# A change to a kernel

A Trainium2 kernel in raw Bass. Each change is traced through the code before it is run; then its result is given, and at the end why.

## The inputs

From the reference program:

~~~python
D_MODEL = 1024
BATCH = 1
SEQ = 512
DEPTH = 2
GRID_W = 64
CTX_LEN = 256
N_EVEN = (DEPTH + 1) // 2
N_ODD = DEPTH // 2
FOURIER_GROUPS = 4
FOURIER_DIM = 128
FOURIER_WIDTH = FOURIER_GROUPS * FOURIER_DIM
NA_HEADS = 8
NA_HEAD_DIM = 64
NA_WIDTH = NA_HEADS * NA_HEAD_DIM
NA_KH_MAX = 8
NA_KW = 16
AB_IN = FOURIER_WIDTH + 3 * NA_WIDTH
AB_OUT = FOURIER_WIDTH + NA_WIDTH
DIFF_HEADS = 8
DIFF_HEAD_DIM = 64
DIFF_V_DIM = 2 * DIFF_HEAD_DIM
DIFF_QK_WIDTH = DIFF_HEADS * 2 * DIFF_HEAD_DIM
DIFF_V_WIDTH = DIFF_HEADS * DIFF_V_DIM
ROPE_THETA = 10000.0
Q_BLOCK = 128
MLP_HIDDEN = 4 * D_MODEL
NORM_EPS = 1e-6
SUBLN_EPS = 1e-5
NEG_INF = -1e30
kernel_name = 'hybrid_fourier_natten_diffattn_dit'
_drawn_inputs = setup_inputs
def setup_inputs(seed: int = 0) -> dict:
    key = jax.random.key(seed)
    ks = jax.random.split(key, 22)
    D = D_MODEL
    def nrm(k, shape, scale):
        return jax.random.normal(k, shape, jnp.float32) * scale
    return {
        'x': nrm(ks[0], (BATCH, SEQ, D), 1.0),
        'c': nrm(ks[1], (BATCH, D), 1.0),
        'ctx': nrm(ks[2], (BATCH, CTX_LEN, D), 1.0),
        'c_ctx': nrm(ks[3], (D,), 1.0),
        'w_mod': nrm(ks[4], (DEPTH, D, 6 * D), 0.5 * D ** -0.5),
        'b_mod': nrm(ks[5], (DEPTH, 6 * D), 0.02),
        'norm_mix_g': 1.0 + nrm(ks[6], (DEPTH, D), 0.02),
        'norm_mlp_g': 1.0 + nrm(ks[7], (DEPTH, D), 0.02),
        'w_mlp_in': nrm(ks[8], (DEPTH, D, MLP_HIDDEN), D ** -0.5),
        'w_mlp_out': nrm(ks[9], (DEPTH, MLP_HIDDEN, D), MLP_HIDDEN ** -0.5),
        'w_in_ab': nrm(ks[10], (N_EVEN, D, AB_IN), D ** -0.5),
        'w_out_ab': nrm(ks[11], (N_EVEN, AB_OUT, D), AB_OUT ** -0.5),
        'na_rpb': nrm(ks[12], (N_EVEN, NA_HEADS, 2 * NA_KH_MAX - 1, 2 * NA_KW - 1), 0.1),
        'w_qkv_diff': nrm(ks[13], (N_ODD, D, 2 * DIFF_QK_WIDTH + DIFF_V_WIDTH), D ** -0.5),
        'w_out_diff': nrm(ks[14], (N_ODD, DIFF_V_WIDTH, D), DIFF_V_WIDTH ** -0.5),
        'diff_lq1': nrm(ks[15], (N_ODD, DIFF_HEAD_DIM), 0.1),
        'diff_lk1': nrm(ks[16], (N_ODD, DIFF_HEAD_DIM), 0.1),
        'diff_lq2': nrm(ks[17], (N_ODD, DIFF_HEAD_DIM), 0.1),
        'diff_lk2': nrm(ks[18], (N_ODD, DIFF_HEAD_DIM), 0.1),
        'diff_subln_g': 1.0 + nrm(ks[19], (N_ODD, DIFF_V_DIM), 0.02),
        'final_norm_g': 1.0 + nrm(ks[20], (D,), 0.02),
    }
def setup_inputs(seed=0):
    import zlib
    import numpy as np
    out = dict(_drawn_inputs(seed))
    spreads = {}
    factors = {'norm_mix_g': 8.0,
     'norm_mlp_g': 4.524,
     'na_rpb': 8.0,
     'diff_lq1': 6.785,
     'diff_lk1': 8.0,
     'diff_lq2': 7.208,
     'diff_lk2': 200.0,
     'diff_subln_g': 200.0,
     'final_norm_g': 25.963}
    for name, (base, spread) in spreads.items():
        noise = np.random.default_rng([zlib.crc32(name.encode()), seed]).standard_normal(out[name].shape)
        drawn = base * np.exp(spread * noise) if base else spread * noise
        out[name] = jnp.asarray(drawn.astype(out[name].dtype))
    for name, factor in factors.items():
        out[name] = (out[name] * factor).astype(out[name].dtype)
    return out
~~~

## The kernel

This version passes the check below. Parts that the changes do not touch are left out, as marked.

~~~python
from contextlib import ExitStack, contextmanager
import numpy as np
import concourse.bass as bass
from concourse import mybir
F32 = mybir.dt.float32
F32R = mybir.dt.float32r
ALU = mybir.AluOpType
ACT = mybir.ActivationFunctionType
AX = mybir.AxisListType
P = 128
D = 1024
KT = D // P
LAT, CTX = 512, 256
TOK = LAT + CTX
NT = TOK // P
ROWS, COLS = 8, 64
HEADS, HD = 8, 64
# ... lines 18 to 21 left out
STAGES = [("f", 4), ("q0", 4), ("k0", 4), ("dft", 5), ("v0", 4), ("out0", 8), ("mlp0", 64),
          ("k1", 8), ("q1", 8), ("v1", 8), ("out1", 8), ("mlp1", 64)]
FIRST, UNITS = {}, 0
for _name, _n in STAGES:
    FIRST[_name] = UNITS
    UNITS += _n
SLOTS = 4
AHEAD = 3
WINDOW = [0, 64, 192, 256]
VARIANT = [0, 1, 1, 2]
PE_MODS = 12
RING = 4
MOD_AT = {4 * j: (j, range(0, 4)) for j in range(3)}
MOD_AT |= {4 * j + 1: (j, range(4, 8)) for j in range(3)}
# ... lines 36 to 41 stand in the diff
        self.eng, self.sem, self.n = eng, sem, 0
    def wait(self, ins):
        ins.then_inc(self.sem, 1)
        self.n = self.n + 1
        self.eng.wait_ge(self.sem, self.n)
    @contextmanager
    def loop(self, count, per):
        base = self.n
# ... lines 50 to 53 left out
def build(nc, t):
    ctx = ExitStack()
    with ctx:
# ... lines 57 to 83 left out
        ones_r = const("ones", [P, P], F32R)
# ... lines 85 to 91 left out
        stat = const("stat", [P, 64])
# ... lines 93 to 97 left out
        lam_t = const("lam_t", [P, 8])
# ... lines 99 to 114 left out
        diag = at("diag", [P, NT, P], F32, scr + size(5, TOK))
# ... lines 116 to 155 left out
        q1 = at("q1", [P, HEADS, LAT], F32, rest)
        k1 = at("k1", [P, HEADS, TOK], F32, rest + size(HEADS, LAT))
        v1 = at("v1", [P, NT, D], F32, rest + size(HEADS, LAT + TOK))
# ... lines 159 to 163 left out
        aqh = [at(f"aqh{p}", [P, LAT], F32R, pair_at[p]) for p in range(2)]
        aql = [at(f"aql{p}", [P, LAT], F32R, pair_at[p] + size(LAT)) for p in range(2)]
        akh = [at(f"akh{p}", [P, TOK], F32R, pair_at[p] + size(2, LAT)) for p in range(2)]
        akl = [at(f"akl{p}", [P, TOK], F32R, pair_at[p] + size(2, LAT) + size(TOK)) for p in range(2)]
        turn_at = a_at + size(4, LAT + TOK)
        aturn = [at(f"aturn{p}", [P, NT, 256], F32, turn_at + p * size(NT, 256)) for p in range(2)]
        o_raw = at("o_raw", [P, HEADS, LAT], F32, turn_at + 2 * size(NT, 256))
        assert turn_at + 2 * size(NT, 256) + size(HEADS, LAT) <= raw_at
        aprob = at("aprob", [P, 3, 2, TOK], F32, cs_at)
        l_at = cs_at + size(6, TOK)
        l_first = at("l_first", [P, 4 * HEADS], F32, l_at)
# ... lines 175 to 180 left out
        osq = [at(f"osq{i}", [P, LAT], F32, sq_at[i]) for i in range(HEADS)]
# ... lines 182 to 186 left out
        ps = ctx.enter_context(nc.psum_tensor("ps", [P, 8, 512], F32))
        ones = ones_r[:].bitcast(F32)
        def sem(name):
            return ctx.enter_context(nc.semaphore(name))
# ... lines 191 to 194 left out
        oneh_in = sem("oneh_in")
        hi_made = sem("hi_made")
        lo_made = sem("lo_made")
        unit_done = sem("unit_done")
# ... lines 199 to 255 left out
        pv_made = sem("pv_made")
        ident_ok = sem("ident_ok")
        bh_made = sem("bh_made")
        bl_made = sem("bl_made")
        oh_made = sem("oh_made")
        od_made = sem("od_made")
        ol_made = sem("ol_made")
        rope_read = sem("rope_read")
# ... lines 264 to 271 stand in the diff
        s1 = sem("s1")
        m1 = sem("m1")
        e1 = sem("e1")
        c1 = sem("c1")
        a1 = sem("a1")
        tr1 = sem("tr1")
        th1 = sem("th1")
        pv1 = sem("pv1")
        o1 = sem("o1")
        sub_sq = sem("sub_sq")
        sub_mm = sem("sub_mm")
        sub_sqrt = sem("sub_sqrt")
# ... lines 284 to 296 left out
            if m < 4:
                return m % 3, 16 * (m // 3 + 1)
            return (2, 16 * (m // 2)) if m % 2 == 0 else (3, 16 * ((m - 3) // 2))
        def mod_chunk(b, j):
            return 12 + b if j == 0 else 15 + j + 2 * b
        def mod_banks(m):
            return (m % 2, 2 + m % 2) if m < 4 else (4 + m % 2, 6 + m % 2)
        def keys(t_):
# ... lines 305 to 313 stand in the diff
            m = 12 * layer + 2 * chunk + k // 4
            return mods[:, m, v, k % 4:k % 4 + 1]
        def xa(layer, b, i):
            return 40 * layer + 8 + 8 * b + i
        def ha(layer, b, i):
            return 32 * layer + 8 * b + i
        both = ((0, 0, LAT), (1, LAT, CTX))
        V_BANK = [0, 1, 2, 3, 6, 7]
        NORM_TOK = [TOK, TOK, TOK, LAT, LAT]
        PAIRS = LAT // 256
        def parts(n):
            return [(xl, 0, slice(0, LAT))] + ([(xc, 1, slice(LAT, TOK))] if n == TOK else [])
        ADDED = {1: 0, 2: 32, 3: 40, 4: 72}
        def part(i, j):
            if i < 3:
                return (xl, 0, slice(0, LAT), slice(0, LAT)) if j == 0 else (xc, 1, slice(0, CTX), slice(LAT, TOK))
            half = slice(256 * j, 256 * j + 256)
# ... lines 331 to 335 left out
        def _(sp):
# ... lines 337 to 339 left out
            def load_half_mod(m):
                i = mod_slot(m)[0]
                for j in range(2):
                    sl = slice(4 * j, 4 * j + 4)
                    sp.dma_start(mod_w[i][:, sl], t["w_mod"][m][:, sl]).then_inc(big_in[i][j], 16)
# ... lines 345 to 351 left out
            def load_unit(u, s, first=False):
                if not first:
# ... lines 354 to 372 left out
            sp.wait_ge(unit_done, FIRST["v0"] + 1)
# ... lines 374 to 395 left out
            def mlp_loads(layer, b, mod):
                for i in range(16):
                    u = FIRST[f"mlp{layer}"] + i
                    load_unit(u + SLOTS + 16 * b, u % SLOTS)
                    if mod and i in MOD_AT:
                        j, ks = MOD_AT[i]
# ... lines 402 to 411 left out
            sp.wait_ge(kl1, 2)
            sp.dma_start(oneh[:], t["oneh"]).then_inc(oneh_in, 16)
            sp.wait_ge(kl1, HEADS)
            sp.dma_start(selh[:], t["selh"]).then_inc(oneh_in, 16)
# ... lines 416 to 427 left out
        def _(pool):
            def low(u, s):
                pool.wait_ge(hi_made, u + 1)
                nc.gpsimd.tensor_tensor(w_lo[:, s], raw[:, s], w_hi[:, s].bitcast(F32),
                                        op=ALU.subtract).then_inc(lo_made, 1)
# ... lines 433 to 435 left out
            def norm(i):
                pool.wait_ge(h_made, KT * i + 1)
                for k in range(1, KT):
                    pool.wait_ge(hh_made, KT * i + k + 1)
                    nc.gpsimd.tensor_tensor(h_lo[:, k, 0:NORM_TOK[i]], tmp_b[:, k % 2, 0:NORM_TOK[i]],
                                            h_hi[:, k, 0:NORM_TOK[i]].bitcast(F32),
                                            op=ALU.subtract).then_inc(h_made, 1)
# ... lines 443 to 454 left out
            def bias_masked(hp):
                pool.wait_ge(bias_in[hp % 2], 32 * (hp // 2 + 1))
                for i in range(2):
                    bv = bias[:, hp % 2, i].rearrange("p v (c r) -> p v c r", r=ROWS)
                    for v in range(3):
                        ins = nc.gpsimd.tensor_tensor(bv[:, v], mask[:, v].unsqueeze(2).broadcast_to([P, 32, ROWS]),
                                                      bv[:, v], op=ALU.subtract)
                ins.then_inc(bias_ok, 1)
                pool.wait_ge(bias_ok, hp + 1)
            def bias_low(hp, v):
                for i in range(2):
                    pool.wait_ge(bh_made, 6 * hp + 2 * v + i + 1)
                    nc.gpsimd.tensor_tensor(bias_lo[:, hp % 2, i, v], bias[:, hp % 2, i, v], bias_hi[i][v][:].bitcast(F32),
                                            op=ALU.subtract).then_inc(bl_made, 1)
            def heads_low(hp):
                if hp == 1:
                    pool.wait_ge(unit_done, FIRST["out0"])
                pool.wait_ge(qh_made, hp + 1)
                nc.gpsimd.tensor_tensor(q_lo[hp][:], q0[:, hp], q_hi[hp][:].bitcast(F32), op=ALU.subtract).then_inc(ql_made, 1)
                pool.wait_ge(kh_made, hp + 1)
                nc.gpsimd.tensor_tensor(k_lo[hp][:], k0[:, hp], k_hi[hp][:].bitcast(F32), op=ALU.subtract).then_inc(kl_made, 1)
            def out_low(j):
                hp, sl = j // 3, slice(256 * (j % 3), 256 * (j % 3) + 256)
                pool.wait_ge(oh_made, j + 1)
                nc.gpsimd.tensor_tensor(o0_lo[:, hp, sl], o0_raw[j % 2][:], o0_hi[:, hp, sl].bitcast(F32),
                                        op=ALU.subtract).then_inc(ol_made, 1)
# ... lines 481 to 500 left out
                    bias_low(hp + 1, 2)
            for j in range(3):
                out_low(3 * HPAIRS - 3 + j)
            lows(FIRST["out0"], FIRST["mlp0"] - 1)
            norm(1)
            lows(FIRST["mlp0"] - 1, FIRST["mlp0"])
            mlp(0)
            norm(2)
# ... lines 509 to 537 stand in the diff
            mlp(1)
        @block.scalar
        def _(act):
            def high(u, s, n):
                act.wait_ge(raw_in[s], n)
                if not isinstance(u, int) or u >= SLOTS:
                    act.wait_ge(unit_done, u - (SLOTS - 1))
                nc.scalar.activation(w_hi[:, s], raw[:, s], ACT.Copy).then_inc(hi_made, 1)
            def high_u(u):
# ... lines 547 to 549 left out
            def squares(i, m):
# ... lines 551 to 554 left out
                elif i:
                    act.wait_ge(sqp_summed[1], 2 * i)
                for x, _, cols in parts(NORM_TOK[i]):
                    ins = nc.scalar.activation(tmp_b[:, m % 2, cols], x[:, m], ACT.Square)
                ins.then_inc(sq_made, 1)
            def squares_part(i, m, j):
                x, _, cols, tok = part(i, j)
                if i and j == 0:
                    act.wait_ge(first_added, 2 * (i - 1) + m - 5)
                elif i:
                    act.wait_ge(x_added, ADDED[i] + m + 1)
                act.wait_ge(sq_summed, 6 * i + m - 1)
                nc.scalar.activation(tmp_b[:, m % 2, tok], x[:, m, cols], ACT.Square).then_inc(sqp_made[j], 1)
            def norm_root(i, j):
                c = slice(part(i, j)[3].start // P, part(i, j)[3].stop // P)
                act.wait_ge(norm_sum, 2 * i + j + 1)
                nc.scalar.activation(stat[:, 40 + c.start:40 + c.stop], ps[:, 6 + j, 0:width(c)],
                                     ACT.Sqrt, bias=eps_c[:, 0:1], scale=1.0 / D).then_inc(norm_sqrt, 1)
# ... lines 573 to 579 left out
            def norm(i):
                n = NORM_TOK[i]
                for k in range(KT):
                    if k == 0:
                        for j in range(2):
                            _, v, _, tok = part(i, j)
                            act.wait_ge(first_t if j == 0 else t_made, i + 1 if j == 0 else KT * i + 1)
                            ins = nc.scalar.activation(tmp_b[:, 0, tok], tmp_a[:, 0, tok], ACT.Identity,
                                                       scale=gs[:, i, v, 0:1], bias=gate(i // 2, 3 * (i % 2), v, 0))
# ... lines 589 to 593 left out
                    for _, v, cols in parts(n):
                        ins = nc.scalar.activation(tmp_b[:, k % 2, cols], tmp_a[:, k % 2, cols], ACT.Identity,
                                                   scale=gs[:, i, v, k:k + 1],
                                                   bias=gate(i // 2, 3 * (i % 2), v, k))
                    ins.then_inc(aff_made, 1)
            def mlp(layer):
                u0 = FIRST[f"mlp{layer}"]
                def blk(b, last):
                    for i in range(16):
# ... lines 603 to 605 left out
                        if i < 8:
                            act.wait_ge(unit_done, u + 16 * b + 1)
# ... lines 608 to 622 left out
            nc.scalar.activation(ctmp[:], cond[:], ACT.Exp, scale=-1.0).then_inc(exp_c, 1)
            act.wait_ge(lam_mm, 1)
            nc.scalar.activation(lam_t[:, 2:4], ps[:, 6, 0:2], ACT.Exp).then_inc(lam_exp, 1)
# ... lines 626 to 647 left out
            for i in range(4):
                u = FIRST["f"] + i
                high_u(u + AHEAD)
                act.wait_ge(unit_done, u + 1)
# ... lines 652 to 658 left out
            for name, dst, scale in (("q0", q0, -1.0 / 8), ("k0", k0, 1.0)):
                for i in range(4):
                    u = FIRST[name] + i
                    high_u(u + AHEAD)
                    act.wait_ge(unit_done, u + 1)
# ... lines 664 to 670 left out
            for n in range(2 * NT):
                act.wait_ge(u_mm, n + 1)
                nc.scalar.activation(u_hi[:, n // 2, 2 * (n % 2):2 * (n % 2) + 2].rearrange("p g c -> p (g c)"),
                                     ps[:, V_BANK[n % 6]], ACT.Copy).then_inc(u_hi_s, 1)
            for i in range(5):
                high_u(FIRST["dft"] + i + AHEAD)
            for g in range(4):
                act.wait_ge(unit_done, FIRST["dft"] + 4)
                nc.scalar.activation(y_hi[:, g, 0:LAT], ps[:, g], ACT.Copy).then_inc(y_hi_s, 1)
            for g in range(2):
                act.wait_ge(unit_done, FIRST["dft"] + 5)
# ... lines 682 to 685 left out
            def queries_high(hp):
                if hp == 1:
                    act.wait_ge(unit_done, FIRST["out0"])
# ... lines 689 to 697 left out
            def exps0(g, i):
# ... lines 699 to 702 left out
                nc.scalar.activation(prob0[:, c, 0:w], ps[:, c, 0:w], ACT.Exp, scale=-1.0, bias=stat[:, c:c + 1],
                                     accum_out=stat[:, 4 + c:5 + c]).then_inc(e_made, 1)
# ... lines 705 to 719 left out
            act.wait_ge(unit_done, FIRST["out0"])
            for n in range(NT):
                nc.scalar.activation(v0[:, n], ps[:, V_BANK[n]], ACT.Copy).then_inc(v0_out, 1)
            for g in range(NTILES + 5):
                hp, t_ = g // NT, g % NT
# ... lines 725 to 727 left out
                if hp + 1 < HPAIRS:
                    if t_ == 0:
                        queries_high(hp + 1)
                    elif t_ == 1:
                        bias_high(hp + 1, 0)
                    elif t_ == 2:
                        keys_high(hp + 1)
                    elif t_ < 5:
# ... lines 736 to 750 left out
            norm(2)
            high_u(FIRST["k1"] + AHEAD - 1)
            for i in range(16):
                u = FIRST["k1"] + i
                high_u(u + AHEAD)
                if i < 8:
                    act.wait_ge(unit_done, u + 1)
                    nc.scalar.activation(k1[:, i, LAT:TOK], ps[:, 2 * (u % 2) + 1, 0:CTX], ACT.Copy).then_inc(kc_out, 1)
# ... lines 759 to 766 stand in the diff
                    high_u(FIRST["v1"] + 4 * j + i + AHEAD)
                if j == 0:
                    act.wait_ge(rope_done, 1)
                else:
# ... lines 771 to 777 stand in the diff
                act.wait_ge(tr1, 2 * n + j + 1)
                if n % 2 == 0 and j == 0 and m >= 2:
                    act.wait_ge(pv1, m - 1)
                nc.scalar.activation(aturn[m % 2][:, 3 * j:3 * j + 3, P * (n % 2):P * (n % 2) + P],
                                     turn_ps.rearrange("p (c q) -> p c q", c=3), ACT.Copy).then_inc(th1, 1)
            def out_copy(m):
                act.wait_ge(pv1, m + 1)
# ... lines 785 to 813 stand in the diff
            act.wait_ge(sub_mm, 2)
            nc.scalar.activation(sub_last[:, 0], ps[0:1, 1], ACT.Sqrt, scale=1.0 / P).then_inc(sub_sqrt, 1)
            for h in range(HEADS):
                act.wait_ge(sub_t, h + 1)
                nc.scalar.activation(o1_hi[:, h], sub_x[:, h % 2], ACT.Copy, scale=subg[:, 1:2]).then_inc(sub_hi, 1)
            for i in range(8):
                u = FIRST["out1"] + i
                if i < 7:
# ... lines 822 to 829 left out
        def _(dve):
            st = Steps(dve, dsteps)
            V = nc.vector
            tt = V.tensor_tensor
            def mod_step(k, target, vs):
                dve.wait_ge(mod_in[k % RING], target)
                w = mod_ring[:, k % RING]
                for v in range(vs):
                    if k == 0:
                        ins = V.tensor_scalar(mod_acc[:, v], w, cact[:, 0, v:v + 1], None, ALU.mult)
                    else:
                        dve.wait_ge(dsteps, st.n + 1 - vs)
                        ins = V.scalar_tensor_tensor(out=mod_acc[:, v], in0=w, scalar=cact[:, k, v:v + 1],
                                                     in1=mod_acc[:, v], op0=ALU.mult, op1=ALU.add)
                    ins.then_inc(dsteps, 1)
                    st.n = st.n + 1
                dve.wait_ge(dsteps, st.n)
                dve.sem_inc(mod_used, 1)
                if k == KT - 1:
                    st.wait(V.tensor_copy(acc_hi[:, 0:vs], mod_acc[:, 0:vs]))
                    tt(acc_lo[:, 0:vs], mod_acc[:, 0:vs], acc_hi[:, 0:vs].bitcast(F32), op=ALU.subtract).then_inc(mod_summed, 1)
            def extract(b, j, vs):
                m = mod_chunk(b, j)
                dve.wait_ge(mod_rows, 3 * b + j + 1)
                idb = ident[:].unsqueeze(1).broadcast_to([P, 4, P])
                acc = mod_acc[:].rearrange("p v (c q) -> p v c q", c=4)
                for v in range(vs):
                    ins = tt(acc[:, v], ps[:, 4 + v].rearrange("p (c q) -> p c q", c=4), idb, op=ALU.mult)
                    ins.then_inc(dsteps, 1)
                    st.n = st.n + 1
                dve.wait_ge(dsteps, st.n)
                st.wait(V.tensor_reduce(modr[:, 0:vs], acc[:, 0:vs], AX.X, ALU.add))
# ... lines 862 to 865 left out
            def scales(i):
                m = 12 * (i // 2) + 2 * (1 + 3 * (i % 2))
                dve.wait_ge(mod_done, m + 2 if i < 2 else 24)
                for v in range(2 if i < 3 else 1):
                    ins = V.scalar_tensor_tensor(out=gs[:, i, v].rearrange("p (a b) -> p a b", a=2),
                                                 in0=mods[:, m:m + 2, v, :], scalar=1.0,
                                                 in1=gains[:, i].rearrange("p (a b) -> p a b", a=2),
                                                 op0=ALU.add, op1=ALU.mult)
                st.wait(ins)
            def sum_squares(i, m):
                n = NORM_TOK[i]
                dve.wait_ge(sq_made, 6 * i + m + 1)
                if m == 0:
                    V.tensor_copy(ssum[:, 0:n], tmp_b[:, 0, 0:n]).then_inc(sq_summed, 1)
# ... lines 880 to 882 left out
            def sum_part(i, m, j):
                tok = part(i, j)[3]
# ... lines 885 to 888 left out
                tt(ssum[:, tok], ssum[:, tok], tmp_b[:, m % 2, tok], op=ALU.add).then_inc(sqp_summed[j], 1)
            def norm_root(i, j):
                c0, c1 = part(i, j)[3].start // P, part(i, j)[3].stop // P
                dve.wait_ge(norm_sqrt, 2 * i + j + 1)
                st.wait(V.reciprocal(stat[:, 48 + c0:48 + c1], stat[:, 40 + c0:40 + c1]))
# ... lines 894 to 896 left out
            def add_part(i, m, j):
                x, v, cols, _ = part(i, j)
# ... lines 899 to 902 left out
                else:
                    dve.wait_ge(unit_done, u + 1)
                    dve.wait_ge(x_added, ADDED[i] + m)
                V.scalar_tensor_tensor(out=x[:, m, cols], in0=ps[:, 2 * (u % 2) + j, 0:width(cols)],
                                       scalar=gate((i - 1) // 2, 2 if i % 2 else 5, v, m), in1=x[:, m, cols],
                                       op0=ALU.mult, op1=ALU.add).then_inc(x_added if j else first_added, 1)
# ... lines 909 to 920 left out
            def norm(i):
                n = NORM_TOK[i]
                for k in range(KT + 1):
                    if k < KT:
                        if k >= 2:
                            dve.wait_ge(aff_made, KT * i + k - 1)
                        for j in range(2):
                            x, _, cols, tok = part(i, j)
# ... lines 929 to 934 left out
                    if k >= 1:
                        dve.wait_ge(aff_made, KT * i + k)
                        V.tensor_copy(h_hi[:, k - 1, 0:n], tmp_b[:, (k - 1) % 2, 0:n]).then_inc(hh_made, 1)
                    if k == 1:
                        dve.wait_ge(hh_made, KT * i + 1)
                        tt(h_lo[:, 0, 0:n], tmp_b[:, 0, 0:n], h_hi[:, 0, 0:n].bitcast(F32),
                           op=ALU.subtract).then_inc(h_made, 1)
            def add_x(layer, units, par, i, m, count):
                dve.wait_ge(unit_done, units)
# ... lines 944 to 949 left out
            def hidden(layer, b, i):
# ... lines 951 to 958 left out
                st.wait(V.tensor_copy(hid_hi[:, i, 0:n], tmp_b[:, i % 2, 0:n]))
                tt(hid_lo[:, i, 0:n], tmp_b[:, i % 2, 0:n], hid_hi[:, i, 0:n].bitcast(F32),
                   op=ALU.subtract).then_inc(hid_made, 1)
            def mlp(layer):
                u0 = FIRST[f"mlp{layer}"]
                def blk(b, last):
                    for i in range(16):
                        u = u0 + i
                        def steps():
                            j, ks = MOD_AT.get(i, (0, ()))
# ... lines 969 to 992 left out
            st.wait(V.memset(cact_wide[:], 0.0))
            st.wait(V.memset(mod_acc[:, 0, 0:P], 1.0))
            st.wait(V.tensor_copy(ones_r[:], mod_acc[:, 0, 0:P]))
            V.memset(eps_c[:, 0:1], EPS)
            st.wait(V.memset(eps_c[:, 1:2], SUB_EPS))
# ... lines 998 to 1000 left out
            tt(lam_t[0:HD, 0:2], lam[:, :, 0], lam[:, :, 1], op=ALU.mult).then_inc(lam_ok, 1)
            dve.wait_ge(exp_c, 1)
            st.wait(V.tensor_scalar(ctmp[:], ctmp[:], 1.0, None, ALU.add))
            st.wait(V.reciprocal(ctmp[:], ctmp[:]))
            st.wait(tt(cact[:], cond[:], ctmp[:], op=ALU.mult))
            V.tensor_copy(cact_wide[:, :, 0:2], cact[:]).then_inc(cact_ok, 1)
            V.tensor_reduce(group_sum[:], ident[:].rearrange("p (g v) -> p v g", g=4)[:, 0:2], AX.X, ALU.add).then_inc(group_ok, 1)
            V.tensor_scalar(subg[:, 1:2], subg[:, 0:1], 1.0 - LAM_INIT, None, ALU.mult)
            dve.wait_ge(lam_exp, 1)
            st.wait(V.scalar_tensor_tensor(out=lam_t[:, 4:5], in0=lam_t[:, 3:4], scalar=LAM_INIT,
                                           in1=lam_t[:, 2:3], op0=ALU.subtract, op1=ALU.subtract))
            def half_add(m):
                dve.wait_ge(half_turned, m + 1)
                tt(mods[:, m], ps[:, mod_banks(m)[1], 0:8].rearrange("p (c v) -> p v c", v=2),
                   b_mod[:, m].unsqueeze(1).broadcast_to([P, 2, 4]), op=ALU.add).then_inc(mod_done, 1)
# ... lines 1016 to 1028 left out
            for i in range(12):
# ... lines 1030 to 1036 left out
                if i == 4:
                    dve.wait_ge(dft_hi_s, 1)
                    tt(dft_lo[:], dft_raw[:], dft_hi[:].bitcast(F32), op=ALU.subtract).then_inc(dft_lo_s, 1)
# ... lines 1040 to 1042 left out
            for n in range(2 * NT):
                sl = slice(2 * (n % 2), 2 * (n % 2) + 2)
                dve.wait_ge(u_hi_s, n + 1)
                tt(u_lo[:, n // 2, sl].rearrange("p g c -> p (g c)"), ps[:, V_BANK[n % 6]],
                   u_hi[:, n // 2, sl].rearrange("p g c -> p (g c)").bitcast(F32), op=ALU.subtract).then_inc(u_lo_s, 1)
            scales(1)
            for g in range(4):
                dve.wait_ge(y_hi_s, g + 1)
                tt(y_lo[:, g, 0:LAT], ps[:, g], y_hi[:, g, 0:LAT].bitcast(F32), op=ALU.subtract).then_inc(y_lo_s, 1)
            for g in range(2):
                dve.wait_ge(y_hi_s, 5 + g)
                sl = slice(2 * g, 2 * g + 2)
                tt(y_lo[:, sl, LAT:TOK], ps[:, 6 + g].rearrange("p (g c) -> p g c", g=2),
                   y_hi[:, sl, LAT:TOK].bitcast(F32), op=ALU.subtract).then_inc(y_lo_s, 1)
            def least(g, i):
                dve.wait_ge(s_made, 2 * g + i + 1)
                c = 2 * (g % 2) + i
                V.tensor_reduce(stat[:, c:c + 1], ps[:, c, 0:span(g)], AX.X, ALU.min).then_inc(m_made, 1)
            def inverse(g):
# ... lines 1062 to 1065 left out
                V.reciprocal(stat[:, r:r + 2], stat[:, c:c + 2]).then_inc(r_made, 1)
            def turned(g, i):
# ... lines 1068 to 1070 left out
                V.tensor_copy(pt0[:, 2 * (g % 2) + i, 0:span(g)], ps[:, 4 + i, 0:span(g)]).then_inc(th_made, 1)
            def out_scaled(j):
                dve.wait_ge(rows_out, j + 1)
                tt(o0_raw[j % 2][:], ps[:, 6 + j % 2, 0:256], o0_raw[j % 2][:], op=ALU.mult).then_inc(od_made, 1)
# ... lines 1075 to 1098 left out
            for i in range(16):
                u = FIRST["k1"] + i
                src = ps[:, 2 * (u % 2), 0:LAT]
                dst = k1[:, i, 0:LAT] if i < 8 else q1[:, i - 8]
                f = 1.0 if i < 8 else -1.0 / 8
                dve.wait_ge(unit_done, u + 1)
                st.wait(V.stream_shuffle(rt[:, 0], src, swap))
                V.scalar_tensor_tensor(out=rt[:, 1], in0=src, scalar=f, in1=cosb[:], op0=ALU.mult,
                                       op1=ALU.mult).then_inc(rope_read, 1)
                st.wait(V.scalar_tensor_tensor(out=rt[:, 2], in0=rt[:, 0], scalar=f, in1=sinb[:], op0=ALU.mult, op1=ALU.mult))
# ... lines 1109 to 1125 stand in the diff
                                       in1=aprob[:, n % 3, 0], op0=ALU.mult, op1=ALU.add).then_inc(a1, 1)
            def eps_terms(n0, n1):
# ... lines 1128 to 1142 stand in the diff
            for h in range(HEADS + 1):
                if h == 3:
                    dve.wait_ge(sub_sqrt, 2)
                    V.reciprocal(sub_last[:, 1], sub_last[:, 0]).then_inc(sub_rec, 1)
                if h < HEADS:
                    dve.wait_ge(sub_bc, h + 1)
                    if h >= 2:
                        dve.wait_ge(sub_lo, h - 1)
                    tt(sub_x[:, h % 2], o_raw[:, h], ps[:, 4 + h % 2], op=ALU.mult).then_inc(sub_t, 1)
                if h >= 1:
                    dve.wait_ge(sub_hi, h)
                    V.scalar_tensor_tensor(out=o1_lo[:, h - 1], in0=sub_x[:, (h - 1) % 2], scalar=subg[:, 1:2],
                                           in1=o1_hi[:, h - 1].bitcast(F32), op0=ALU.mult,
                                           op1=ALU.subtract).then_inc(sub_lo, 1)
            for i in range(6):
                u = FIRST["out1"] + i
# ... lines 1159 to 1164 left out
            for j in range(2):
                cols = part(4, j)[2]
                dve.wait_ge(norm_rows, 8 + j + 1)
                for k in range(KT):
                    V.scalar_tensor_tensor(out=out_t[:, k, cols], in0=xl[:, k, cols], scalar=gains[:, 4, k:k + 1],
                                           in1=ps[:, 6 + j, 0:width(cols)], op0=ALU.mult, op1=ALU.mult
                                           ).then_inc(out_made, 1)
        @block.tensor
        def _(pe):
            mm = nc.tensor.matmul
            def three(out, a, b, start, stop, last=None):
                mm(out, a[0], b[1], start=start, stop=False)
                mm(out, a[1], b[0], start=False, stop=False)
                return mm(out, a[0], b[0], start=False, stop=stop)
            def unit(u, s, par, hi, lo, chunks, k_wait=None):
# ... lines 1180 to 1187 left out
                ins.then_inc(unit_done, 1)
            def unit_pair(u, s, par, hi, lo, chunks, second_free, k_wait):
                order = [(0, 0), (0, 1), (1, 0), (1, 1)] + [(j, k) for k in range(2, 6) for j in range(2)]
                for j, k in order + [(0, 6), (0, 7), (1, 6), (1, 7)]:
# ... lines 1192 to 1201 left out
                    if k == KT - 1:
                        ins.then_inc(unit_done, 1)
# ... lines 1204 to 1207 left out
            def mod_mm(b, j):
                pe.wait_ge(mod_done, PE_MODS + 3 * b + j)
                pe.wait_ge(mod_summed, 3 * b + j + 1)
                for v in range(MOD_VS[j]):
                    mm(ps[:, 4 + v], ones_r[:], acc_lo[:, v], start=True, stop=False)
                    ins = mm(ps[:, 4 + v], ones_r[:], acc_hi[:, v], start=False, stop=True)
                ins.then_inc(mod_rows, 1)
            def norm_sums(i, j):
                tok = part(i, j)[3]
# ... lines 1217 to 1221 left out
            def norm_spread(i, j):
                tok = part(i, j)[3]
# ... lines 1224 to 1226 left out
            def tail(i, u, hi, lo):
                def half(m, j):
                    s, tok = (u + m) % SLOTS, part(i, j)[3]
# ... lines 1230 to 1236 left out
                    ins.then_inc(unit_done if j else first_done, 1)
# ... lines 1238 to 1245 left out
            def values(u, j, start, stop, banks_free=None):
# ... lines 1247 to 1256 left out
                ins.then_inc(unit_done, 1)
# ... lines 1258 to 1290 left out
            mm(ps[:, 6, 0:2], ones[0:HD, :], lam_t[0:HD, 0:2], start=True, stop=True).then_inc(lam_mm, 1)
# ... lines 1292 to 1345 left out
            for n in range(2 * NT):
                tok = slice(P * (n // 2), P * (n // 2) + P)
# ... lines 1348 to 1354 left out
            pe.wait_ge(u_lo_s, 2 * NT)
            for i in range(4):
# ... lines 1357 to 1366 left out
                ins.then_inc(unit_done, 1)
# ... lines 1368 to 1376 left out
            ins.then_inc(unit_done, 1)
# ... lines 1378 to 1381 left out
            def scores(g):
# ... lines 1383 to 1390 left out
                tok = slice(P * t_, P * t_ + P)
# ... lines 1392 to 1398 left out
                for j, ks in enumerate(keys(t_)):
                    for n, (a, b) in enumerate(((q_lo, k_hi), (q_hi, k_lo), (q_hi, k_hi))):
                        for i in range(2):
                            ins = mm(ps[:, 2 * (g % 2) + i, 256 * j:256 * j + 256], a[hp][64 * i:64 * i + 64, tok],
                                     b[hp][64 * i:64 * i + 64, ks], start=n == 0 and (t_ >= 4 or j == 1), stop=n == 2)
                            if n == 2 and ks.stop == TOK:
# ... lines 1405 to 1413 left out
            def weigh(g):
                hp, t_, b = g // NT, g % NT, 6 + g // 2 % 2
                pe.wait_ge(th_made, 2 * g + 2)
                pe.wait_ge(r_made, g + 1)
                if g == 0:
                    pe.wait_ge(v0_out, NT)
# ... lines 1420 to 1430 left out
                for i in range(2):
                    r = 8 + 2 * (g % 4) + i
                    mm(ps[64 * i:64 * i + 64, b, 256 + c0:256 + c0 + P], stat[:, r:r + 1].broadcast_to([P, HD]), ident[:],
                       start=True, stop=True)
                for c, v in enumerate(vs):
                    for i in range(2):
                        h = 2 * hp + i
                        ins = mm(ps[64 * i:64 * i + 64, b, c0:c0 + P], v[:, HD * h:HD * h + HD],
# ... lines 1439 to 1462 left out
            unit_pair(FIRST["k1"], FIRST["k1"] % SLOTS, FIRST["k1"] % 2, *h_t, both, lambda: None, h_wait(2))
            for i in range(2, 16):
                u = FIRST["k1"] + i
                pe.wait_ge(rope_read, i - 1)
                if i < 10:
                    pe.wait_ge(kc_out, i - 1)
                unit(u, u % SLOTS, u % 2, *h_t, both if i < 8 else both[:1])
            pe.wait_ge(rope_read, 16)
            for j in range(2):
                for i in range(4):
                    values(FIRST["v1"] + 4 * j + i, i, i == 0, i == 3,
                           (lambda n: pe.wait_ge(v1_out, n + 1)) if j == 1 and i == 0 else None)
# ... lines 1475 to 1513 stand in the diff
                if last:
                    mm(ps[0:1, 1], ones[:, 0:1], osq[h][:], start=True, stop=False)
                else:
                    mm(ps[0:HEADS - 1, 0], oneh[:, h, 0:HEADS - 1], osq[h][:], start=h == 0, stop=False)
                if h >= HEADS - 2:
                    pe.wait_ge(leps_ok, 2 if last else 1)
                    le = l_eps[:].rearrange("p (h t) -> p t h", t=4)
                    for t_ in range(4):
                        tok = slice(P * t_, P * t_ + P)
                        if last:
                            ins = mm(ps[0:1, 1, tok], le[:, t_, h:], ident[:], start=False, stop=t_ == 3)
                        else:
                            ins = mm(ps[0:HEADS - 1, 0, tok], le[:, t_, 0:HEADS - 1], ident[:], start=False, stop=t_ == 3)
# ... lines 1527 to 1549 stand in the diff
                if h >= 2:
                    pe.wait_ge(sub_t, h - 1)
                if h < HEADS - 1:
                    mm(ps[:, 4 + h % 2], selh[0:HEADS - 1, h], sub_r[0:HEADS - 1, 1], start=True, stop=True).then_inc(sub_bc, 1)
                else:
                    pe.wait_ge(sub_rec, 2)
                    mm(ps[:, 4 + h % 2], ones[0:1, :], sub_last[:, 1], start=True, stop=True).then_inc(sub_bc, 1)
            def head_wait(k):
# ... lines 1558 to 1563 left out
            u = FIRST["out1"]
            unit_pair(u, u % SLOTS, u % 2, *o_t, both[:1], lambda: None, head_wait)
            for i in range(2, 6):
                u = FIRST["out1"] + i
# ... lines 1568 to 1575 left out
def _stationary(w):
    n = w.shape[1] // P
    return w.reshape(KT, P, n, P).transpose(2, 1, 0, 3).reshape(n, P, D)
def _moving(w):
    n = w.shape[1] // 512
    return w.reshape(4, 2, P, n, 512).transpose(3, 0, 2, 1, 4).reshape(4 * n, P, D)
def _mlp(w_in, w_out):
    u = []
    for b in range(HID_BLOCKS):
        u += [_stationary(w_in[:, D * b:D * b + D]), _stationary(w_out[D * b:D * b + D])]
    return u
def _dft(n, order, scale):
    a = 2 * np.pi * (np.outer(order, order) % n) / n
    return np.stack([np.cos(a), -np.sin(a)]) * scale
def _tables():
    order = _order()
    cs = _dft(LAT, order, (LAT * P) ** -0.5).reshape(2, 2, 2, P, LAT).transpose(0, 1, 3, 2, 4).reshape(4, P, D)
    cc = _dft(CTX, np.arange(CTX), (CTX * P) ** -0.5).reshape(4, P, CTX).transpose(1, 0, 2).reshape(1, P, D)
    units = np.concatenate([cs, cc]).astype(np.float32)
    a = 2 * np.pi * (np.outer(np.arange(P), np.arange(P)) % P) / P
# ... lines 1596 to 1668 left out
~~~

## The check

Each version is built for the chip and then run in the instruction-level simulator with its race detector on. The run must end, and the outputs must be finite and agree with the reference within bounds. A version can fail by a data race, a semaphore race, a deadlock, NaN or inf, wrong values, a read of memory that it has not written, or a refusal by the build. The simulator fills memory that was never written with NaN and refuses most reads of bytes that still belong to an earlier tile.

## Change 1, to the kernel above

~~~diff
--- before.py
+++ after.py
@@ -36,6 +36,7 @@
 MOD_TURN = {4: 0, 8: 1, 12: 2}
 MOD_VS = [2, 1, 1]
 HPAIRS = HEADS // 2
+HOLD = 12
 NTILES = HPAIRS * NT
 class Steps:
     def __init__(self, eng, sem):
@@ -264,8 +265,9 @@
         rope_done = sem("rope_done")
         kc_out = sem("kc_out")
         v1_out = sem("v1_out")
-        jh1 = sem("jh1")
-        jl1 = sem("jl1")
+        v1_dve = sem("v1_dve")
+        qh1 = sem("qh1")
+        ql1 = sem("ql1")
         kh1 = sem("kh1")
         kl1 = sem("kl1")
         leps_ok = sem("leps_ok")
@@ -305,9 +307,9 @@
             return [slice(LAT, TOK)] if t_ >= 4 else [slice(WINDOW[t_], WINDOW[t_] + 256), slice(LAT, TOK)]
         def span(g):
             return 512 if g % NT < 4 else 256
-        def scores_ps(n, i):
-            b = 2 * ((2 * n + i) % 3)
-            return ps[:, b:b + 2].rearrange("p a b -> p (a b)")[:, 0:TOK]
+        def scores_ps(n):
+            b = 3 * (n % 2)
+            return ps[:, b:b + 3].rearrange("p a b -> p (a b)")
         turn_ps = ps[:, 6, 0:384]
         out_ps = ps[:, 7, 0:256]
         def gate(layer, chunk, v, k):
@@ -509,29 +511,46 @@
             lows(FIRST["k1"] - 1, FIRST["k1"])
             lows(FIRST["k1"], FIRST["out1"] - 1)
             pool.wait_ge(lo_made, FIRST["out1"] + AHEAD - 1)
-            def split1(h):
-                p = h % 2
-                if h == 1:
-                    pool.wait_ge(unit_done, FIRST["out1"])
-                if h >= 2:
-                    pool.wait_ge(s1, 8 * (h - 1))
-                nc.gpsimd.tensor_copy(aqh[p][:], q1[:, h]).then_inc(jh1, 1)
-                pool.wait_ge(jh1, h + 1)
-                nc.gpsimd.tensor_tensor(aql[p][:], q1[:, h], aqh[p][:].bitcast(F32), op=ALU.subtract).then_inc(jl1, 1)
+            def keys_high1(h):
+                nc.gpsimd.tensor_copy(akh[h % 2][:], k1[:, h]).then_inc(kh1, 1)
+            def queries_high1(h):
+                nc.gpsimd.tensor_copy(aqh[h % 2][:], q1[:, h]).then_inc(qh1, 1)
+            def keys_low1(h):
                 pool.wait_ge(kh1, h + 1)
-                nc.gpsimd.tensor_tensor(akl[p][:], k1[:, h], akh[p][:].bitcast(F32), op=ALU.subtract).then_inc(kl1, 1)
-                pool.wait_ge(jl1, h + 1)
+                for sl in (slice(0, 384), slice(384, TOK)):
+                    ins = nc.gpsimd.tensor_tensor(akl[h % 2][:, sl], k1[:, h, sl], akh[h % 2][:, sl].bitcast(F32),
+                                                  op=ALU.subtract)
+                ins.then_inc(kl1, 1)
+            def queries_low1(h):
+                pool.wait_ge(qh1, h + 1)
+                for sl in (slice(0, 256), slice(256, LAT)):
+                    ins = nc.gpsimd.tensor_tensor(aql[h % 2][:, sl], q1[:, h, sl], aqh[h % 2][:, sl].bitcast(F32),
+                                                  op=ALU.subtract)
+                ins.then_inc(ql1, 1)
+            def out_square(m):
+                pool.wait_ge(o1, m + 1)
+                sl = slice(256 * (m % 2), 256 * (m % 2) + 256)
+                ins = nc.gpsimd.tensor_tensor(osq[m // 2][:, sl], o_raw[:, m // 2, sl], o_raw[:, m // 2, sl], op=ALU.mult)
+                if m % 2:
+                    ins.then_inc(sub_sq, 1)
             pool.wait_ge(unit_done, FIRST["v1"] + 6)
             pool.wait_ge(rope_done, 1)
-            split1(0)
+            queries_high1(0)
+            keys_low1(0)
+            queries_low1(0)
             lows(FIRST["out1"] - 1, FIRST["out1"])
             pool.wait_ge(lo_made, FIRST["out1"] + AHEAD)
             for h in range(HEADS):
                 if h + 1 < HEADS:
-                    split1(h + 1)
+                    if h:
+                        pool.wait_ge(s1, 8 * h)
+                        keys_high1(h + 1)
+                    queries_high1(h + 1)
+                    keys_low1(h + 1)
+                    queries_low1(h + 1)
                 if h:
-                    pool.wait_ge(o1, PAIRS * h)
-                    nc.gpsimd.tensor_tensor(osq[h - 1][:], o_raw[:, h - 1], o_raw[:, h - 1], op=ALU.mult).then_inc(sub_sq, 1)
+                    out_square(2 * h - 2)
+                    out_square(2 * h - 1)
             lows(FIRST["out1"], FIRST["mlp1"] - 1)
             norm(3)
             lows(FIRST["mlp1"] - 1, FIRST["mlp1"])
@@ -759,8 +778,6 @@
             def keys_high1(h):
                 if h == 1:
                     act.wait_ge(unit_done, FIRST["out1"])
-                if h >= 2:
-                    act.wait_ge(s1, 8 * (h - 1))
                 nc.scalar.activation(akh[h % 2][:], k1[:, h], ACT.Copy).then_inc(kh1, 1)
             for j in range(2):
                 for i in range(4):
@@ -771,7 +788,7 @@
                     act.wait_ge(unit_done, FIRST["v1"] + 6)
                     keys_high1(0)
                 act.wait_ge(unit_done, FIRST["v1"] + 4 * j + 4)
-                for n in range(NT):
+                for n in range(0, NT, 1 + j):
                     nc.scalar.activation(v1[:, n, 512 * j:512 * j + 512], ps[:, V_BANK[n]], ACT.Copy).then_inc(v1_out, 1)
             def turned1(n, j):
                 m = n // 2
@@ -785,29 +802,27 @@
                 nc.scalar.activation(o_raw[:, m // 2, 256 * (m % 2):256 * (m % 2) + 256], out_ps,
                                      ACT.Copy).then_inc(o1, 1)
             def exps(n, i):
-                act.wait_ge(m1, 2 * n + i + 1)
+                act.wait_ge(m1, 2 * n + 2)
                 if n >= 3 and i == 0:
                     act.wait_ge(tr1, 2 * n - 4)
-                c = 16 + 2 * (n % 3) + i
+                c = 16 + 2 * (n % 2) + i
                 total = stat[:, 22 + n % 3:23 + n % 3] if i else l_first[:, n:n + 1]
-                nc.scalar.activation(aprob[:, n % 3, i], scores_ps(n, i), ACT.Exp, scale=-1.0,
+                nc.scalar.activation(aprob[:, n % 3, i], scores_ps(n)[:, TOK * i:TOK * i + TOK], ACT.Exp, scale=-1.0,
                                      bias=stat[:, c:c + 1], accum_out=total).then_inc(e1, 1)
             N1 = 4 * HEADS
-            for n in range(N1 + 5):
-                h = n // 4
+            keys_high1(1)
+            for n in range(N1 + 4):
                 for i in range(2):
                     if 2 <= n <= N1 + 1:
                         turned1(n - 2, i)
                     if n < N1:
                         exps(n, i)
-                if h + 1 < HEADS and n % 4 == 1:
-                    keys_high1(h + 1)
+                if n >= 5 and n % 2 == 1:
+                    out_copy((n - 5) // 2)
                 if n == N1 + 1:
                     act.wait_ge(sub_mm, 1)
                     nc.scalar.activation(sub_r[0:HEADS - 1, 0], ps[0:HEADS - 1, 0], ACT.Sqrt,
                                          scale=1.0 / P).then_inc(sub_sqrt, 1)
-                if n >= 5 and n % 2 == 1:
-                    out_copy((n - 5) // 2)
             act.wait_ge(sub_sq, HEADS - 1)
             act.wait_ge(o1, HEADS * PAIRS)
             nc.scalar.activation(osq[HEADS - 1][:], o_raw[:, HEADS - 1], ACT.Square).then_inc(sub_sq, 1)
@@ -1109,17 +1124,20 @@
                 dve.wait_ge(rope_read, i + 1)
                 st.wait(tt(dst, rt[:, 1], rt[:, 2], op=ALU.add))
             dve.sem_inc(rope_done, 1)
+            dve.wait_ge(unit_done, FIRST["out1"])
+            for n in range(1, NT, 2):
+                V.tensor_copy(v1[:, n, 512:D], ps[:, V_BANK[n]]).then_inc(v1_dve, 1)
             def least1(n):
                 for i in range(2):
-                    dve.wait_ge(s1, 2 * n + i + 1)
-                    c = 16 + 2 * (n % 3) + i
-                    V.tensor_reduce(stat[:, c:c + 1], scores_ps(n, i), AX.X, ALU.min).then_inc(m1, 1)
+                    dve.wait_ge(s1, 2 * n + 2)
+                    c = 16 + 2 * (n % 2) + i
+                    V.tensor_reduce(stat[:, c:c + 1], scores_ps(n)[:, TOK * i:TOK * i + TOK], AX.X, ALU.min).then_inc(m1, 1)
             def ratio(n):
                 dve.wait_ge(e1, 2 * n + 2)
                 c, d = 22 + n % 3, 28 + 2 * (n % 3)
                 st.wait(V.reciprocal(stat[:, d:d + 1], stat[:, c:c + 1]))
-                st.wait(V.scalar_tensor_tensor(out=stat[:, d + 1:d + 2], in0=stat[:, d:d + 1], scalar=lam_t[:, 4:5],
-                                               in1=l_first[:, n:n + 1], op0=ALU.mult, op1=ALU.mult))
+                st.wait(V.tensor_scalar(stat[:, d + 1:d + 2], stat[:, d:d + 1], lam_t[:, 4:5], l_first[:, n:n + 1],
+                                        ALU.mult, ALU.mult))
             def combine(n):
                 d = 29 + 2 * (n % 3)
                 V.scalar_tensor_tensor(out=aprob[:, n % 3, 0], in0=aprob[:, n % 3, 1], scalar=stat[:, d:d + 1],
@@ -1128,15 +1146,16 @@
                 V.scalar_tensor_tensor(out=l_eps[:, n0:n1], in0=l_first[:, n0:n1], scalar=SUB_EPS * P,
                                        in1=l_first[:, n0:n1], op0=ALU.mult, op1=ALU.mult).then_inc(leps_ok, 1)
             N1 = 4 * HEADS
-            for n in range(N1 + 1):
-                if n < N1:
-                    least1(n)
-                if n >= 1:
-                    ratio(n - 1)
-                    combine(n - 1)
+            least1(0)
+            least1(1)
+            for n in range(N1):
+                ratio(n)
+                combine(n)
+                if n + 2 < N1:
+                    least1(n + 2)
                 if n == N1 - 3:
                     eps_terms(0, N1 - 4)
-                if n == N1:
+                if n == N1 - 1:
                     eps_terms(N1 - 4, N1)
             dve.wait_ge(sub_sqrt, 1)
             V.reciprocal(sub_r[0:HEADS - 1, 1], sub_r[0:HEADS - 1, 0]).then_inc(sub_rec, 1)
@@ -1475,39 +1494,42 @@
             def scores1(n):
                 h, p = n // 4, n // 4 % 2
                 if n % 4 == 0:
-                    pe.wait_ge(jl1, h + 1)
+                    pe.wait_ge(ql1, h + 1)
                     pe.wait_ge(kl1, h + 1)
-                if n >= 1:
-                    pe.wait_ge(e1, 2 * n - 1)
+                if n >= 2:
+                    pe.wait_ge(e1, 2 * n - 2)
+                elif n == 0:
+                    pe.wait_ge(v1_out, NT + 2)
+                    pe.wait_ge(v1_dve, 1)
                 else:
-                    pe.wait_ge(v1_out, NT + 4)
+                    pe.wait_ge(v1_dve, 2)
                 tok = slice(P * (n % 4), P * (n % 4) + P)
                 for j, (a, b) in enumerate(((aql, akh), (aqh, akl), (aqh, akh))):
-                    for ks in (slice(0, LAT), slice(LAT, TOK)):
-                        for i in range(2):
-                            ins = mm(scores_ps(n, i)[:, ks], a[p][64 * i:64 * i + 64, tok], b[p][64 * i:64 * i + 64, ks],
-                                     start=j == 0, stop=j == 2)
-                            if j == 2 and ks.stop == TOK:
-                                ins.then_inc(s1, 1)
+                    for i, first, end in ((0, 0, 512), (1, 0, 256), (1, 256, TOK), (0, 512, TOK)):
+                        ins = mm(scores_ps(n)[:, TOK * i + first:TOK * i + end], a[p][64 * i:64 * i + 64, tok],
+                                 b[p][64 * i:64 * i + 64, first:end], start=j == 0 and (i == 1 or first == 0), stop=j == 2)
+                        if j == 2 and end == TOK:
+                            ins.then_inc(s1, 1)
             def turn1(n, j):
                 if j == 0:
                     pe.wait_ge(a1, n + 1)
                 if n or j:
                     pe.wait_ge(th1, 2 * n + j)
                 else:
-                    pe.wait_ge(v1_out, 2 * NT)
+                    pe.wait_ge(v1_out, NT + 3)
                 for c in range(3):
                     ins = nc.tensor.transpose(turn_ps[:, P * c:P * c + P],
                                               aprob[:, n % 3, 0, P * (3 * j + c):P * (3 * j + c) + P], ident[:])
                 ins.then_inc(tr1, 1)
-            def weigh1(m):
+            def weigh1(m, j):
                 h = m // 2
-                pe.wait_ge(th1, 4 * m + 4)
-                if m >= 1:
+                pe.wait_ge(th1, 4 * m + 3 + j)
+                if m >= 1 and j == 0:
                     pe.wait_ge(o1, m)
-                for c in range(NT):
+                for c in range(3 * j, 3 * j + 3):
                     ins = mm(out_ps, v1[:, c, P * h:P * h + P], aturn[m % 2][:, c], start=c == 0, stop=c == NT - 1)
-                ins.then_inc(pv1, 1)
+                if j:
+                    ins.then_inc(pv1, 1)
             def sub_sums(h):
                 last = h == HEADS - 1
                 pe.wait_ge(sub_sq, h + 1)
@@ -1527,23 +1549,29 @@
                     ins.then_inc(sub_mm, 1)
             N1 = 4 * HEADS
             scores1(0)
-            for n in range(N1 + 4):
-                if n + 1 < N1:
-                    scores1(n + 1)
+            scores1(1)
+            pe.wait_ge(v1_dve, 3)
+            for _ in range(HOLD):
+                mm(ps[:, 7].rearrange("p (c q) -> p c q", c=4), ones_r[:],
+                   ones_r[:].unsqueeze(1).broadcast_to([P, 4, P]), start=True, stop=True)
+            for n in range(N1 + 1):
+                if n + 2 < N1:
+                    scores1(n + 2)
+                if n >= 1:
+                    turn1(n - 1, 1)
+                if n >= 3:
+                    weigh1((n - 3) // 2, (n - 3) % 2)
+                if n == N1 - 1:
+                    pe.wait_ge(oneh_in, 32)
+                    for h in range(4):
+                        sub_sums(h)
                 if n == N1:
-                    pe.wait_ge(e1, 2 * N1)
-                    pe.wait_ge(oneh_in, 32)
-                    for h in range(5):
+                    for h in range(4, HEADS - 1):
                         sub_sums(h)
-                if 1 <= n <= N1:
-                    turn1(n - 1, 0)
-                if n >= 4 and n % 2 == 0:
-                    weigh1((n - 4) // 2)
-                if 1 <= n <= N1:
-                    turn1(n - 1, 1)
-                if n == N1:
-                    for h in range(5, HEADS - 1):
-                        sub_sums(h)
+                if n < N1:
+                    turn1(n, 0)
+            weigh1(N1 // 2 - 1, 0)
+            weigh1(N1 // 2 - 1, 1)
             sub_sums(HEADS - 1)
             pe.wait_ge(sub_rec, 1)
             def spread_head(h):
~~~

### Trace

1. The diff in order:
 - `HOLD = 12` is added.
 - Semaphores `jh1`/`jl1` become `qh1`/`ql1`, and `v1_dve` is new.
 - `scores_ps(n)` is now one three-bank window, banks 0-2 or 3-5.
 - Pool: split1 becomes key/query high/low functions, with `out_square` in halves.
 - ACT: the `s1` wait leaves `keys_high1`, the j=1 `v1` copies take even n only, `exps` waits on both minima, and the loop is N1+4.
 - DVE: copies odd `v1` tiles, `least1` uses stat 16..19, `ratio` uses `tensor_scalar`, and minima run two ahead.
 - PE: scores run two ahead, `weigh1` is in halves, twelve filler matmuls go to bank 7, and `sub_sums` moves earlier.

2. PSUM layout. Window n has 1536 columns. Segment (0,0,512) is bank b. (1,0,256) is columns 768..1023, the upper half of b+1. (1,256,768) is bank b+2. (0,512,768) is columns 512..767, the lower half of b+1. No segment crosses a bank. Does the shared bank lose a group? `start` for the last segment is False. The Trainium skill's PSUM page says a start clears the whole bank's bits, so (1,0,256) clears b+1 first, and (0,512,768) finds clear bits and overwrites. For j=1,2 no start is given, so by the bits both halves accumulate. By the bits, the values are right.

3. Could row tiles 0 and 64 write b+1 together? Between (1,0,256) and (0,512,768) stands (1,256,768), on the same row tile as the first, so it must follow that one's streaming. On the way back, (0,512,768) is followed by (0,0,512) on row tile 0 before (1,0,256) returns. The TensorE page has matmuls start and complete in program order. Every same-bank pair of different row tiles has a full matmul between them.

4. Window reuse. s1 rises twice per n, and `least1(n)` waits for 2n+2. `exps(n, i)` waits m1 >= 2n+2, so both DVE reads of shared bank b+1 are over before ACT reads. `scores1(n)` waits e1 >= 2n-2, which is both exps of n-2: n=2 waits 2, n=16 waits 30, n=31 waits 60. stat columns 16+2*(n%2)+i are rewritten by `least1(n+2)`, behind scores1(n+2) and so behind exps(n). Closed.

5. Entry to the attention. ACT copies banks 0,1,2,3,6,7 for j=0 (v1_out 6), then n=0,2,4, banks 0,2,6 (v1_out 7,8,9). DVE waits `unit_done` for all v1 units and copies n=1,3,5, banks 1,3,7 (v1_dve 1,2,3). `scores1(0)` needs banks 0,1,2 and waits NT+2=8 and v1_dve 1. `scores1(1)` needs bank 3 and waits 2. The fillers in bank 7 wait 3. `turn1(0,0)` in bank 6 waits NT+3=9. These waits also cover every `v1` byte that `weigh1` reads.

6. Fillers: ones_r stationary and a broadcast [P,4,P] of it moving, 512 columns into one bank, both F32R. `weigh1(0,0)` starts at c=0 and overwrites columns 0..255, so the value 128 is never used.

7. Probability buffers. `exps(n,0)` for n>=3 waits tr1 >= 2n-4, which is turn1(n-3,1), itself behind a1 of n-3. So aprob n%3 is free of both combine and transposes. stat 22+n%3 is rewritten by exps(n+3,1), after m1 from least1(n+3), which DVE issues after ratio(n)'s `st.wait`. `tensor_scalar` takes two [P,1] scalars, both fp32, which the DVE scalar page requires to share a dtype; the product is unchanged.

8. `weigh1(m,j)` reads chunks 3j..3j+2 and waits th1 >= 4m+3+j, which is turned1(2m+1,j): m=0 gives 3,4; m=15 gives 63,64. In the loop n=3 runs (0,0), n=4 (0,1) and n=32 (14,1), then (15,0),(15,1) follow. The accumulation in bank 7 meets no other start there. aturn reuse waits pv1 m-1, raised only on j=1.

9. Deadlock? PE trip 0: scores1(2) needs exps(0), which needs least1(0), issued first. turn1(0,0) needs combine(0). Trip 1: scores1(3) needs exps(1), then turn1(0,1) needs th1 1, which ACT gives at n=2 before exps(2,0). Middle trip 2m+3: weigh1(m,0) needs o1 m from ACT trip 2m+3, whose out_copy needs pv1 m from PE trip 2m+2; its exps need scores1(2m+3) from PE trip 2m+1. No cycle. Last: ACT n=33 runs turned1(31,1), out_copy(14), then waits sub_mm 1. PE trip 32 reaches sub_sums(6) after turn1(31,1) and weigh1(14,1), needing sub_sq 7, which is o1 14 from ACT n=31. out_copy(15) comes at n=35. It runs through.

10. The removed `e1 2*N1` wait: sub_sums(0) writes bank 0 in trip 31. Is exps(30) done there? turn1(30,0) in trip 30 waited a1 31, and combine(30) waited e1 62. Bank 0's last readers are finished; exps(31) reads banks 3-5. leps_ok 1 covers l_first 0..27, exactly heads 0..6.

11. Pool. kh1 is raised by ACT to 2, and Pool waits for 2 in keys_low1(1) before its own third increment, so no wait has two sources. `pool.wait_ge(s1, 8*h)` protects the pair of parity h+1, last read by head h-1. Removed: the `unit_done` wait of head 1. keys_low1(1) waits kh1 2, behind ACT's wait for all v1 units, and queries_low1(1) follows. Only queries_high1(1) lacks it; it has v1+6, and lo_made out1+3, whose high waited unit_done out1-1. Does aqh[1] overlie something the last v1 unit reads? `pair_at` is left out. `turn_at = a_at + size(4, LAT + TOK)` suggests contiguous pairs of 2560 floats; if a_at opened an activation buffer of 768-float tiles, aqh[1] would be floats 2560..3071, in tile 3, already free. No conflict is visible.

12. SP loads `oneh` at kl1 2 and `selh` at kl1 8. kl1 now rises before that head's query low part. Their addresses are left out, so an overlap with q1 cannot be shown.

13. out_square waits o1 m+1 per half. sub_sq rises on odd m, 7 times, and ACT gives the eighth.

14. Weighing: every printed count closes, and no certain fault appears. The riskiest new access is the shared bank b+1, closed by `start=j == 0 and (i == 1 or first == 0)` together with the wait m1 >= 2n+2. What remains is a possible race through the unseen placements of steps 11 and 12. The forecast is a pass.

Verdict before the run: it passes the check (chance of passing: 76 in 100).

### Result

The version failed with a data race.

~~~text
PsumBankConflict: PSUM bank conflict (core 0): PE WRITE(ps) and the earlier PE WRITE(ps) both use PSUM bank 1, partitions 0-31, and nothing orders them: the earlier instruction is PE instruction #6131 and engine PE is only synchronized with PE instructions through #6129. PSUM collision: two Tensor Engine matmuls from different row tiles (stationary operands at SBUF partitions 64 and 0, tiling mode 64x128) write the same PSUM bank quadrant (partitions 0-127 and 0-127) without ordering. The PE array runs different row tiles of one tiling mode concurrently; on trn2 this is NRT error 1004 (PSUM_COLLISION) at 4 or more fp32 columns per matmul and silently wrong sums at 1-2 columns.
Prior Instruction I-10830 :  PE Matmult out=[dt.float32@ps_set+768:[[4096, 128], [1, 256]]] in=[dt.float32r@akh0_139_set+49152:[[768, 64], [1, 256]], dt.float32r@aql0_137_set+32768:[[512, 64], [1, 128]]] start_tensor_calc=True stop_tensor_calc=False tile_size=(64, 128) tile_position=(64, 0) 
Current Instruction I-10832 :  PE Matmult out=[dt.float32@ps_set+512:[[4096, 128], [1, 256]]] in=[dt.float32r@akh0_139_set+512:[[768, 64], [1, 256]], dt.float32r@aql0_137_set:[[512, 64], [1, 128]]] start_tensor_calc=False stop_tensor_calc=False tile_size=(64, 128) tile_position=(0, 0) 
~~~

## Trying a fix

The message names two TensorE writes of bank 1 in `scores1(0)`, pass j=0. Prior I-10830, PE #6131, is segment (1,0,256) at column 768, from row tile 64. Current I-10832 is (0,512,768) at column 512, from row tile 0. PE is synchronized only through #6129. Step 3 relied on I-10831 standing between them, but program order does not keep different row tiles apart in one bank. The change's three-bank `scores_ps(n)` put both score maps in bank b+1, and the segment loop crosses row tiles there five times per window. While both score maps share bank b+1, a repair needs a completion wait or an explicit drain at every crossing. Finishing all three passes of (0,512,768) before (1,0,256) leaves one crossing per window, cheaper than waiting at five. No other printed change mixes row tiles in a bank without a wait.

~~~diff
--- before.py
+++ after.py
@@ -1505,10 +1505,13 @@
                     pe.wait_ge(v1_dve, 2)
                 tok = slice(P * (n % 4), P * (n % 4) + P)
-                for j, (a, b) in enumerate(((aql, akh), (aqh, akl), (aqh, akh))):
-                    for i, first, end in ((0, 0, 512), (1, 0, 256), (1, 256, TOK), (0, 512, TOK)):
-                        ins = mm(scores_ps(n)[:, TOK * i + first:TOK * i + end], a[p][64 * i:64 * i + 64, tok],
-                                 b[p][64 * i:64 * i + 64, first:end], start=j == 0 and (i == 1 or first == 0), stop=j == 2)
-                        if j == 2 and end == TOK:
-                            ins.then_inc(s1, 1)
+                for half, segments in enumerate((((0, 512, TOK), (1, 256, TOK)), ((0, 0, 512), (1, 0, 256)))):
+                    if half:
+                        pe.wait_ge(s1, 2 * n + 1)
+                    for j, (a, b) in enumerate(((aql, akh), (aqh, akl), (aqh, akh))):
+                        for i, first, end in segments:
+                            ins = mm(scores_ps(n)[:, TOK * i + first:TOK * i + end], a[p][64 * i:64 * i + 64, tok],
+                                     b[p][64 * i:64 * i + 64, first:end], start=j == 0, stop=j == 2)
+                            if j == 2 and (first == 512 or (i == 1 and first == 0)):
+                                ins.then_inc(s1, 1)
             def turn1(n, j):
                 if j == 0:
~~~

The wait for `s1` 2n+1 orders the completed (0,512,768) group before (1,0,256). Each window still raises `s1` twice, the second time on its last matmul, so 2n+2 and 8h keep their meaning. The second start in bank b+1 clears bits only; the finished columns keep their data. Window reuse stays behind `e1`. No cyclic wait arises, since PE waits on its own issued matmul. The main risk is a hidden race in the unprinted placements of `oneh`, `selh` or `aqh`. Chance of passing: 80 in 100.

The patched version passed the check.

The run confirms that waiting for `s1` at 2n+1 orders the bank b+1 writes; the patched version was not run on a chip. The patch cures the fault. It holds back (0,0,512) too, which shares bank b with no other row tile, so the fault did not require that part of the order. The unprinted placements that the forecast feared raised no failure.

## Why change 1 failed

The rule that decides the case is in the message and the Trainium skill's PSUM page: different row tiles may not write one bank at once, and software must synchronise them.

In the kernel before change 1, `b = 2 * ((2 * n + i) % 3)` gave each `i` its own bank pair.

The skill measured such collisions on trn2 as error 1004 or wrong sums. Whether this pair, with a matmul between, overlaps on a chip was not tested.

The trace in hindsight. Step 3 went wrong. It found the right pair and closed it with "Every same-bank pair of different row tiles has a full matmul between them", taking program-ordered starts and ends to mean that the writes cannot overlap. The TensorE page shows matmuls on different row tiles starting about 4 ns apart, and the PSUM page leaves it to software to synchronise their writes to one bank.

The printed tuple `((0, 0, 512), (1, 0, 256), (1, 256, TOK), (0, 512, TOK))`, with the slices `64 * i:64 * i + 64` and no `wait_ge` in the loop, showed it before the run.

Step 14 repeated the error: `start=` and the `m1` wait order accumulation flags and readers, not two PE writers. Step 11 guessed at where `a_at` lies; the verdict needed no such guess.

To carry over. When a change packs two outputs into one PSUM bank, compare the start partitions of their stationary operands: if the row tiles differ within one tiling mode and the outputs share a quadrant, look for a semaphore wait, direct or through another engine, or an explicit drain, that puts the later write after the earlier one's completion, since PE queue order or a matmul in between does not count.
